# Two-layer attention trunk: compressed, selected, windowed, then sink attention, with gates

A Trainium2 kernel in Tile, and a series of changes to it. Each change is traced through the code, then its result is given.

The kernel runs two attention layers over 256 rows of width 1024, handled as two halves of 128 rows. The sync queue loads weights into `wraw` tiles, and `split_w` turns each into a high part `wh` and a low part `wl` in F32R, so that `proj` can add three TensorE products in a PSUM bank. `q_prep` and `k_prep` apply rotation and normalisation on VectorE, ScalarE and GpSimd, and transposes through the "pt" banks fill `qTs` and the key tiles, save the compressed-key columns of `kt`, which `compress` transposes through "pz". `attend0` and `attend1` compute scores, exponentials, transposed probabilities and value products for four heads at a time, and `out_proj` adds the residual. Tile orders all of this through tracked reads and writes and through the slot counts of each tag.

## The inputs

The reference program's inputs, by name, type and shape:

~~~text
x: float32 [1, 256, 1024]
positions: int32 [1, 256]
norm_gains: float32 [2, 1024]
a_w_in: float32 [1, 1024, 3632]
a_q_gain: float32 [1, 64]
a_k_gain: float32 [1, 3, 64]
a_cmp_pos: float32 [1, 2, 32, 64]
a_cmp_w1: float32 [1, 2, 2048, 64]
a_cmp_w2: float32 [1, 2, 64, 64]
a_w_out: float32 [1, 1024, 1024]
b_w_in: float32 [1, 1024, 2304]
b_q_gain: float32 [1, 64]
b_k_gain: float32 [1, 64]
b_sinks: float32 [1, 16]
b_w_out: float32 [1, 1024, 1024]
c_w_in: float32 [0, 1024, 4112]
c_forget_bias: float32 [0, 16]
c_q_gain: float32 [0, 64]
c_k_gain: float32 [0, 64]
c_w_out: float32 [0, 1024, 1024]
~~~

## The kernel

This version passes the check below.

~~~python
from contextlib import ExitStack
import numpy as np
import concourse.bass as bass
import concourse.tile as tile
from concourse import mybir
from concourse.masks import make_identity
from concourse._compat import with_exitstack
F32 = mybir.dt.float32
F32R = mybir.dt.float32r
BF = mybir.dt.bfloat16
I32 = mybir.dt.int32
AF = mybir.ActivationFunctionType
ALU = mybir.AluOpType
AX = mybir.AxisListType
PSUM = bass.MemoryType.PSUM
T = 256
D = 1024
HD = 64
NH = 16
EPS = 1e-6
NEG = -1e30
HP, HPZ, HPS, HPT, HPQ, HPF = 200, 200, 0, 100, 250, 0
HPC, HPK = 300, 250
RSC, QLO = 'p', 'd'
WPS = ('d', 'd', 'd', 'd', 'd', 'd', 'd', 'd', 'd')
PHASES = (4, 13, 23, 29, 37, 43, 49, 55)
PSC0 = 'dp'
PSC1 = 'pp'
PSL = 'pppd'
SQE = 'aaaa'
RSK, KLO = 'p', 'dp'
OZH, QHI, KHI = 'a', 'a', 'a'
KTM = 'pd'
ZE = 'dp'
OZL, RTE, SSE = 'd', 'p', 'd'
NQS, NW1, NWARM, NRAW, NWHL, NP, NPT = 2, 4, 13, 5, 5, 10, 5
TWO_PI_1 = 6.28125
TWO_PI_2 = float((np.float32(2 * np.pi - 6.28125).view(np.int32) & np.int32(-4096)).view(np.float32))
TWO_PI_3 = float(np.float32(2 * np.pi - 6.28125 - TWO_PI_2))
INV_2PI = float(np.float32(1.0 / (2 * np.pi)))
MAGIC = 12582912.0
PI_LOW = 3.1415925
class Pool:
    def __init__(self, eng):
        self.eng = eng
    def tensor_tensor(self, out, a, b, op):
        self.eng.tensor_tensor(out, a, b, op=op)
    def tensor_scalar(self, out, a, s0, s1, op0, op1=None):
        if op1 is None:
            s1, op1 = 1.0, ALU.mult
        self.eng.tensor_scalar(out, a, s0, s1, op0=op0, op1=op1)
    def memset(self, out, value):
        self.eng.memset(out, value)
    def tensor_copy(self, out, a):
        self.eng.tensor_scalar(out, a, 1.0, 1.0, op0=ALU.mult, op1=ALU.mult)
def swap_halves(ap, n):
    p, h, d = ap.ap
    return bass.AP(tensor=ap.tensor, offset=ap.offset + 32, ap=[list(p), list(h), [-32, 2], [1, 32]])
def halves(ap):
    return ap.rearrange("p n (a b) -> p n a b", a=2)
@with_exitstack
def tile_hybrid_trunk(ctx: ExitStack, tc: tile.TileContext, x, positions, norm_gains, a_w_in, a_cmp_pos,
                      a_cmp_w2, a_w_out, b_w_in, b_w_out, small, cmp_w1, out):
    nc = tc.nc
    pool = Pool(nc.gpsimd)
    ENG = {'d': nc.vector, 'p': pool}
    xd = x[0]
    outd = out[0]
    awi, awo, bwi, bwo = a_w_in[0], a_w_out[0], b_w_in[0], b_w_out[0]
    const = ctx.enter_context(tc.tile_pool(name="const", bufs=1))
    wpool = ctx.enter_context(tc.tile_pool(name="wpool", bufs=NWHL))
    work = ctx.enter_context(tc.tile_pool(name="work", bufs=2))
    ps_s = ctx.enter_context(tc.tile_pool(name="ps_s", bufs=2, space=PSUM))
    ps_t = ctx.enter_context(tc.tile_pool(name="ps_t", bufs=2, space=PSUM))
    ps_a = ctx.enter_context(tc.tile_pool(name="ps_a", bufs=1, space=PSUM))
    def bank(name, tag="s"):
        return ps_s.tile([128, 512], F32, name=name, tag=tag)
    def banks(name, tag="acc"):
        return [bank(f"{name}{h}", tag) for h in range(2)]
    def mm(o, l, r, start, stop):
        nc.tensor.matmul(o, lhsT=l, rhs=r, start=start, stop=stop)
    warm = work.tile([128, 256], BF, name="warm", tag="sq", bufs=1)
    nc.gpsimd.memset(warm, 0.0)
    def warm_up(n):
        pw = bank("pw", "acc")
        for i in range(n):
            mm(pw[:, 0:256], warm[:, 0:128], warm, True, True)
    def load_x(name):
        xt = work.tile([128, 2, D], F32, name=name, tag="big", bufs=1)
        for h in range(2):
            nc.sync.dma_start(xt[:, h], xd[h * 128:(h + 1) * 128, :])
        return [xt[:, h] for h in range(2)]
    nload, NLOW = [0], 4
    npt = [0]
    WHS = ('aap', 'a', 'aad', 'aad', 'a', 'a', 'a', 'a', 'a')
    PTE = 'a'
    def copy_to(eng, dst, src):
        if eng == 'a':
            nc.scalar.activation(dst, src, AF.Copy)
        else:
            ENG[eng].tensor_copy(dst, src)
    def load_raw(w, k0, nk, c0, n, step=None):
        raw = wpool.tile([128, nk, n], F32, name="wraw", tag="wraw", bufs=NRAW)
        for k in range(0, nk, step or nk):
            ks = slice((k0 + k) * 128, (k0 + k + (step or nk)) * 128)
            nc.sync.dma_start(raw[:, k:k + (step or nk)], w[ks, c0:c0 + n].rearrange("(k p) n -> p k n", p=128))
        return raw
    def split_w(raw, step=None):
        wh = wpool.tile(list(raw.shape), F32R, name="wh", tag="wh")
        wl = wpool.tile(list(raw.shape), F32R, name="wl", tag="wl")
        with tc.high_priority(offset=HP if nload[0] >= NLOW else 0):
            hp_ = WHS[sum(nload[0] >= n for n in PHASES)]
            for k in range(0, raw.shape[1], step or raw.shape[1]):
                ks = slice(k, k + (step or raw.shape[1]))
                copy_to(hp_[nload[0] % len(hp_)], wh[:, ks], raw[:, ks])
            pat = WPS[sum(nload[0] >= n for n in PHASES)]
            eng = pat[nload[0] % len(pat)]
            nload[0] += 1
            cut = {'d': raw.shape[1], 'p': 0, 'b': raw.shape[1] // 2}[eng]
            cuts = [(nc.vector, slice(0, cut)), (pool, slice(cut, raw.shape[1]))]
            if step:
                cuts = [((nc.vector, pool)[k >= cut], slice(k, k + 1)) for k in range(raw.shape[1])]
            for e_, ks in cuts:
                if ks.stop > ks.start:
                    e_.tensor_tensor(wl[:, ks], raw[:, ks], wh[:, ks].bitcast(F32), op=ALU.subtract)
        return wh, wl
    def load_w(w, k0, nk, c0, n):
        return split_w(load_raw(w, k0, nk, c0, n))
    xt0 = work.tile([128, 2, D], F32, name="x", tag="big", bufs=1)
    xh = [xt0[:, h] for h in range(2)]
    grows = work.tile([16, 128], F32, name="grows", tag="rt2")
    posi = const.tile([128, 2], I32, name="posi")
    sm = work.tile([128, 432], F32, name="sm", tag="zt", bufs=1)
    first_w = []
    FK = 1
    def early(c):
        if c in "abcd":
            h, n = "abcd".index(c) // 2, "abcd".index(c) % 2
            nc.sync.dma_start(xh[h][:, 512 * n:512 * n + 512], xd[128 * h:128 * h + 128, 512 * n:512 * n + 512])
        elif c == "g":
            nc.sync.dma_start(grows, norm_gains.rearrange("l (k p) -> (l k) p", p=128))
        elif c == "p":
            nc.sync.dma_start(posi, positions.rearrange("o (h p) -> p (o h)", p=128))
        elif c == "m":
            nc.sync.dma_start(sm, bass.AP(tensor=small.tensor, offset=small.offset, ap=[[0, 128], [1, 432]]))
        else:
            n = len(first_w)
            first_w.append(load_raw(awi, 2 * n, 2, 1024, 512, 1 if n < FK else None))
    for c in 'acgwbdmpww':
        early(c)
    warm_up(NWARM)
    ident0 = work.tile([128, 128], F32, name="ident0", tag="rt1")
    make_identity(nc, ident0)
    identr = const.tile([128, 128], F32R, name="identr")
    nc.vector.tensor_copy(identr, ident0)
    ident = identr.bitcast(F32)
    gT = const.tile([128, 16], F32, name="gT")
    pg = ps_t.tile([128, 16], F32, name="pg", tag="pt")
    nc.tensor.transpose(pg, grows, ident[0:16, 0:16])
    nc.vector.tensor_copy(gT, pg)
    mask = const.tile([128, 512], F32, name="mask")
    cmask = const.tile([128, 2, 16], F32, name="cmask")
    valid = const.tile([128, 1], F32, name="valid")
    hmask = const.tile([64, 4], F32, name="hmask")
    def make_masks():
        nc.gpsimd.memset(mask, 0.0)
        nc.gpsimd.memset(cmask, 0.0)
        for c in (128, 384):
            nc.gpsimd.affine_select(out=mask[:, c:c + 128], in_=mask[:, c:c + 128], pattern=[[-1, 128]],
                                    compare_op=ALU.is_ge, fill=NEG, base=0, channel_multiplier=1)
        nc.gpsimd.affine_select(out=mask[:, 0:128], in_=mask[:, 0:128], pattern=[[1, 128]], compare_op=ALU.is_gt, fill=NEG,
                                base=0, channel_multiplier=-1)
        nc.gpsimd.affine_select(out=cmask, in_=cmask, pattern=[[128, 2], [-16, 16]], compare_op=ALU.is_ge, fill=NEG,
                                base=-31, channel_multiplier=1)
        nc.gpsimd.memset(valid, 1.0)
        nc.gpsimd.affine_select(out=valid, in_=valid, pattern=[[0, 1]], compare_op=ALU.is_ge, fill=0.0, base=-31,
                                channel_multiplier=1)
        nc.gpsimd.memset(hmask, 0.5)
        nc.gpsimd.affine_select(out=hmask, in_=hmask, pattern=[[-16, 4]], compare_op=ALU.is_ge, fill=0.0, base=0,
                                channel_multiplier=1)
        nc.gpsimd.affine_select(out=hmask, in_=hmask, pattern=[[16, 4]], compare_op=ALU.is_ge, fill=0.0, base=15,
                                channel_multiplier=-1)
    halfpi = const.tile([128, 1], F32, name="halfpi")
    nc.gpsimd.memset(halfpi, float(np.pi / 2))
    mhalf = const.tile([128, 1], F32, name="mhalf")
    nc.gpsimd.memset(mhalf, -0.5)
    def rsqrt(dst, src, a, b):
        shape = list(src.shape)
        m = work.tile(shape, F32, name="rs_m", tag="rs_m")
        y = work.tile(shape, F32, name="rs_y", tag="rs_y")
        t = work.tile(shape, F32, name="rs_t", tag="rs_t")
        nc.vector.tensor_scalar(m, src, a, b, op0=ALU.mult, op1=ALU.add)
        nc.vector.tensor_scalar(t.bitcast(I32), m.bitcast(I32), 1, None, op0=ALU.logical_shift_right)
        nc.vector.tensor_scalar(y.bitcast(I32), t.bitcast(I32), -1.0, 1597463007.0, op0=ALU.mult, op1=ALU.add)
        for i in range(3):
            nc.vector.tensor_tensor(t, y, y, op=ALU.mult)
            nc.vector.scalar_tensor_tensor(t, t, -0.5, m, op0=ALU.mult, op1=ALU.mult)
            nc.vector.scalar_tensor_tensor(dst if i == 2 else y, t, 1.5, y, op0=ALU.add, op1=ALU.mult)
    def row_rsqrt(dst, s0, s1, a):
        ss = work.tile(list(dst.shape), F32, name="rs_h", tag="rs_h")
        nc.vector.tensor_tensor(ss, s0, s1, op=ALU.add)
        rsqrt(dst, ss, a, EPS)
    def split(hi, lo, src, first, second):
        copy_to(first, hi, src)
        ENG[second].tensor_tensor(lo, src, hi.bitcast(F32), op=ALU.subtract)
    GE = 'ad'
    def norm_transpose(xt, layer, hT, h, ns=(0, 1)):
        for n in ns:
            pt = ps_t.tile([128, 4, 128], F32, name="ptn", tag="pt")
            for k in range(4):
                nc.tensor.transpose(pt[:, k], xt[:, (4 * n + k) * 128:(4 * n + k + 1) * 128], ident)
            for k in range(4):
                kk = 4 * n + k
                gk = gT[:, 8 * layer + kk:8 * layer + kk + 1]
                hi = hT[:, 0, kk, h * 128:(h + 1) * 128]
                if GE[kk % len(GE)] == 'a':
                    nc.scalar.activation(hi, pt[:, k], AF.Copy, scale=gk)
                else:
                    nc.vector.tensor_scalar(hi, pt[:, k], gk, None, op0=ALU.mult)
                nc.vector.scalar_tensor_tensor(hT[:, 1, kk, h * 128:(h + 1) * 128], pt[:, k], gk, hi.bitcast(F32),
                                               op0=ALU.mult, op1=ALU.subtract)
    def spread(r):
        rows = work.tile([128, T], F32, name="rrows", tag="rrows", bufs=1)
        ones = work.tile([128, 128], F32, name="ones", tag="rt2")
        nc.vector.memset(ones, 1.0)
        pr = ps_t.tile([128, T], F32, name="pr", tag="pt")
        for h in range(2):
            dg = work.tile([128, 128], F32, name="dg", tag="rt1")
            nc.vector.tensor_scalar(dg, ident, r[:, h:h + 1], None, op0=ALU.mult)
            mm(pr[:, h * 128:(h + 1) * 128], ones, dg, True, True)
        nc.scalar.activation(rows, pr, AF.Copy)
        return rows
    def proj(acc, hT, h, w, nk, k0):
        wh, wl = w
        for k in range(nk):
            hh = hT[:, 0, k0 + k, h * 128:(h + 1) * 128]
            hl = hT[:, 1, k0 + k, h * 128:(h + 1) * 128]
            for i, (s, m) in enumerate(((hh, wh), (hh, wl), (hl, wh))):
                mm(acc, s, m[:, k, :], k0 + k == 0 and i == 0, k0 + k == 7 and i == 2)
    def sumsq(dst, ps, n, r):
        sq = work.tile([128, n, HD], F32, name="sq", tag="sq", bufs=1)
        nc.scalar.activation(sq, ps, AF.Square, scale=r)
        ENG[SSE].tensor_reduce(dst, sq, axis=AX.X, op=ALU.add)
    def rope_terms(ps, n, h, tab, eng='d'):
        t1 = work.tile([128, n, HD], F32, name="rt1", tag="rt1")
        t2 = work.tile([128, n, HD], F32, name="rt2", tag="rt2")
        if tab is None:
            c = trig0[:, h, 2, None, None, :].to_broadcast([128, n, 2, 32])
            s = trig0[:, h, None, 0:2, :].to_broadcast([128, n, 2, 32])
        else:
            c = halves(tabc[:, h, tab:tab + 1]).to_broadcast([128, n, 2, 32])
            s = halves(tabs[:, h, tab:tab + 1]).to_broadcast([128, n, 2, 32])
        nc.vector.tensor_tensor(halves(t1), halves(ps), c, op=ALU.mult)
        ENG[eng].tensor_tensor(halves(t2), swap_halves(ps, n), s, op=ALU.mult)
        return t1, t2
    def dup(ap, n):
        return ap[:, :, None, :].to_broadcast([128, n, 2, HD])
    def heads(ap):
        return ap.rearrange("p (n d) -> p n d", d=HD)
    def q_prep(pss, tab, qTs, h0, rf, nrq):
        with tc.high_priority(offset=HPQ):
            ssq = work.tile([128, 2, 8], F32, name="qssq", tag="qssq")
            ts = [rope_terms(pss[h], 8, h, tab, 'd') for h in range(2)]
            for h in range(2):
                sumsq(ssq[:, h], pss[h], 8, rf[:, h:h + 1])
            for h in range(2):
                t1, t2 = ts[h]
                ENG[RTE].tensor_tensor(t1, t1, t2, op=ALU.add)
                qs = work.tile([128, 8, 2, HD], F32R, name="qs", tag="qs", bufs=NQS)
                split(qs[:, :, 0, :], qs[:, :, 1, :], t1, QHI, QLO)
                for b in range(2):
                    pt = ps_t.tile([128, 4, 128], F32R, name="ptq", tag="pt")
                    for i in range(4):
                        nc.tensor.transpose(pt[:, i], qs[:, 4 * b + i].rearrange("p a d -> p (a d)"), identr)
                    nc.scalar.activation(qTs[h][:, h0 + 4 * b:h0 + 4 * b + 4, :], pt, AF.Copy)
            root = work.tile([128, 2, 8], F32, name="qr", tag="qr")
            pool.tensor_scalar(ssq, ssq, 1.0, HD * EPS, op0=ALU.mult, op1=ALU.add)
            pool.tensor_tensor(root, ssq, mhalf[:, :, None].to_broadcast([128, 2, 8]), op=ALU.pow)
            pool.tensor_scalar(nrq[:, :, h0:h0 + 8], root, -1.0, 1.0, op0=ALU.mult, op1=ALU.mult)
    def k_prep(pss, ng, tab, kt, c0, rf):
        with tc.high_priority(offset=HPK):
            ssq = work.tile([128, 2, ng], F32, name="kssq", tag="kssq")
            r = work.tile([128, 2, ng], F32, name="kr", tag="kr")
            for h in range(2):
                sumsq(ssq[:, h], pss[h], ng, rf[:, h:h + 1])
            ts = [rope_terms(pss[h], ng, h, tab, 'd') for h in range(2)]
            pool.tensor_scalar(ssq, ssq, 1.0 / HD, EPS, op0=ALU.mult, op1=ALU.add)
            pool.tensor_tensor(r, ssq, mhalf[:, :, None].to_broadcast([128, 2, ng]), op=ALU.pow)
            for h in range(2):
                t1, t2 = ts[h]
                ENG[RTE].tensor_tensor(t1, t1, t2, op=ALU.add)
                ENG[RSK].tensor_tensor(t1, t1, r[:, h, :, None].to_broadcast([128, ng, HD]), op=ALU.mult)
                kp = work.tile([128, 2, ng, 2, HD], F32R, name="kp", tag="qs", bufs=NQS)
                for part in range(2):
                    ks = kp[:, part]
                    if part == 0:
                        if KHI == 'a':
                            nc.scalar.activation(ks, dup(t1, ng), AF.Copy)
                        else:
                            for a in range(2):
                                ENG[KHI].tensor_copy(ks[:, :, a], t1)
                    else:
                        for a in range(2):
                            ENG[KLO[a]].tensor_tensor(ks[:, :, a], t1, kp[:, 0, :, a].bitcast(F32), op=ALU.subtract)
                    pt = ps_t.tile([128, ng, 128], F32R, name="ptk", tag="pt")
                    for g in range(ng):
                        nc.tensor.transpose(pt[:, g], ks[:, g].rearrange("p a d -> p (a d)"), identr)
                    nc.scalar.activation(kt[:, part, :, c0[h]:c0[h] + 128], pt, AF.Copy)
    def z_gate(hT, wd, c0, zt, g, rows):
        pz = ps_a.tile([128, 2, T], F32, name="pz", tag="pz")
        for c in range(2):
            w = load_w(wd, 0, 8, c0 + 128 * (2 * g + c), 128)
            for k in range(8):
                sh, sl = w[0][:, k, :], w[1][:, k, :]
                for i, (s, m) in enumerate(((sh, hT[:, 0, k]), (sh, hT[:, 1, k]), (sl, hT[:, 0, k]))):
                    mm(pz[:, c], s, m, c == 0 and k == 0 and i == 0, c == 1 and k == 7 and i == 2)
        th = work.tile([128, 2, T], F32, name="zth", tag="zth", bufs=1)
        with tc.high_priority(offset=HPZ):
            zg = zt[:, 2 * g:2 * g + 2, :]
            nc.vector.tensor_tensor(zg, pz, rows[:, None, :].to_broadcast([128, 2, T]), op=ALU.mult)
            nc.scalar.activation(th, zg, AF.Tanh, scale=0.5)
            if ZE[g % len(ZE)] == 'd':
                nc.vector.scalar_tensor_tensor(zg, th, 1.0, zg, op0=ALU.add, op1=ALU.mult)
            else:
                nc.gpsimd.tensor_scalar(th, th, 1.0, 1.0, op0=ALU.add, op1=ALU.mult)
                nc.gpsimd.tensor_tensor(zg, th, zg, op=ALU.mult)
    def blocks2(ap):
        return ap.rearrange("p (b t) -> p b t", b=2)
    def scores(p, s, mk, nr, floor, nm, total):
        nc.vector.tensor_tensor_reduce(out=p, in0=s, in1=mk, scale=nr, scalar=floor, op0=ALU.add, op1=ALU.min,
                                       accum_out=nm)
        nc.scalar.activation(p, p, AF.Exp, scale=-1.0, bias=nm, accum_out=total)
    def finish_unit(po, zt, h, g4, oz):
        if g4 == 3 and h == 1 and 1:
            zs = zt[:, 6:8, 128:256]
            hi, lo = oz[:, 0, 6:8, :], oz[:, 1, 6:8, :]
            of = work.tile([128, 2, 128], F32, name="of", tag="of")
            nc.vector.scalar_tensor_tensor(hi, po, 0.5, zs, op0=ALU.mult, op1=ALU.mult)
            nc.vector.scalar_tensor_tensor(of, po, 0.5, zs, op0=ALU.mult, op1=ALU.mult)
            nc.vector.tensor_tensor(lo, of, hi.bitcast(F32), op=ALU.subtract)
            return
        of = work.tile([128, 2, 128], F32, name="of", tag="of")
        nc.vector.scalar_tensor_tensor(of, po, 0.5, zt[:, 2 * g4:2 * g4 + 2, h * 128:(h + 1) * 128], op0=ALU.mult,
                                       op1=ALU.mult)
        split(oz[:, 0, 2 * g4:2 * g4 + 2, :], oz[:, 1, 2 * g4:2 * g4 + 2, :], of, OZH, OZL)
    def pv(po, blocks, last):
        for i, (v, ptb) in enumerate(reversed(blocks)):
            pr = ptb.rearrange("p (a b) t -> p a b t", b=2)
            for par in range(2):
                mm(po[64 * par:64 * par + 64], v, pr[:, :, par, :], i == 0, last and i == len(blocks) - 1)
    def transpose_p(srcs):
        pt = ps_t.tile([128, 4, 128], F32, name="ptp", tag="pt")
        for i, s in enumerate(srcs):
            nc.tensor.transpose(pt[:, i], s, ident)
        sb = work.tile([128, 4, 128], F32, name="ptsb", tag="ptsb", bufs=NPT)
        with tc.high_priority(offset=HPT):
            copy_to(PTE[npt[0] % len(PTE)], sb, pt)
            npt[0] += 1
        return sb
    def out_proj(oz, w, xt, sq_out, last):
        ws = {}
        pys = [banks("pya", "acc"), banks("pyb", "s")]
        acc = [[pys[n][h] for n in range(2)] for h in range(2)]
        KM = 3
        if last:
            tail = ps_a.tile([128, 256], F32, name="tail", tag="pz")
        order = [(kk, n, h) for n in range(2) for kk in range(KM) for h in range(2)]
        order += [(kk, n, h) for h in range(2) for n in range(2) for kk in range(KM, 4)]
        for kk, n, h in order:
            if (kk, n) not in ws:
                ws[kk, n] = load_w(w, 2 * kk, 2, 512 * n, 512)
            wh, wl = ws[kk, n]
            for k in range(2):
                sh, sl = oz[h][:, 0, 2 * kk + k, :], oz[h][:, 1, 2 * kk + k, :]
                if last and h == 1 and n == 1:
                    continue
                for i, (s, m) in enumerate(((sh, wh), (sh, wl), (sl, wh))):
                    mm(acc[h][n], s, m[:, k, :], kk == 0 and k == 0 and i == 0, kk == 3 and k == 1 and i == 2)
            if last and h == 1 and n == 1:
                for q in range(2):
                    for k in range(2):
                        sh, sl = oz[h][:, 0, 2 * kk + k, :], oz[h][:, 1, 2 * kk + k, :]
                        for i, (s, m) in enumerate(((sh, wh), (sh, wl), (sl, wh))):
                            mm(tail if q else acc[h][n][:, 0:256], s, m[:, k, 256 * q:256 * q + 256],
                               kk == 0 and k == 0 and i == 0, kk == 3 and k == 1 and i == 2)
            if kk == 3:
                sl_ = slice(512 * n, 512 * (n + 1))
                if last:
                    for c0, c1, src in (((512, 768, acc[h][n][:, 0:256]), (768, 1024, tail)) if h == 1 and n == 1
                                        else ((512 * n, 512 * n + 512, acc[h][n]),)):
                        nc.vector.tensor_tensor(xt[h][:, c0:c1], src, xt[h][:, c0:c1], op=ALU.add)
                        nc.sync.dma_start(outd[h * 128:(h + 1) * 128, c0:c1], xt[h][:, c0:c1])
                else:
                    nc.vector.tensor_tensor(xt[h][:, sl_], acc[h][n], xt[h][:, sl_], op=ALU.add)
                    sq = work.tile([128, 512], F32, name="xsq", tag="sq", bufs=1)
                    nc.scalar.activation(sq, xt[h][:, sl_], AF.Square, accum_out=sq_out[:, n, h:h + 1])
    hT = work.tile([128, 2, 8, T], F32R, name="hT", tag="hT", bufs=1)
    r0 = const.tile([128, 2], F32, name="r0")
    r0h = const.tile([128, 2], F32, name="r0h")
    r1 = const.tile([128, 2], F32, name="r1")
    nrq0 = const.tile([128, 2, NH], F32, name="nrq0")
    nrq1 = const.tile([128, 2, NH], F32, name="nrq1")
    with tc.high_priority(offset=1000):
        for n in range(2):
            for h in range(2):
                norm_transpose(xh[h], 0, hT, h, (n,))
    def row_factors():
        sq = work.tile([128, 2, D], F32, name="x2", tag="oz")
        s2 = work.tile([128, 4], F32, name="ss2", tag="sqs")
        for h in range(2):
            for n in range(2):
                xs, so = xh[h][:, 512 * n:512 * n + 512], s2[:, 2 * h + n:2 * h + n + 1]
                if SQE[2 * h + n] == 'a':
                    nc.scalar.activation(sq[:, h, 512 * n:512 * n + 512], xs, AF.Square, accum_out=so)
                else:
                    nc.vector.tensor_tensor_reduce(out=sq[:, h, 512 * n:512 * n + 512], in0=xs, in1=xs, scale=1.0,
                                                   scalar=0.0, op0=ALU.mult, op1=ALU.add, accum_out=so)
        row_rsqrt(r0, s2[:, 0:4:2], s2[:, 1:4:2], 1.0 / D)
        nc.vector.tensor_scalar(r0h, r0, 0.5, None, op0=ALU.mult)
    rows0 = []
    sinks = const.tile([128, NH], F32, name="sinks")
    kgain0 = const.tile([64, HD], F32, name="kgain0")
    posf = const.tile([128, 2], F32, name="posf")
    trig0 = const.tile([128, 2, 3, 32], F32, name="trig0")
    tabc = const.tile([128, 2, 6, HD], F32, name="tabc")
    tabs = const.tile([128, 2, 6, HD], F32, name="tabs")
    nsink = const.tile([128, NH], F32, name="nsink")
    def rope_tables(cp):
        trig = cp.tile([128, 2, 3, 32], F32, name="trig")
        gains = sm[:, 0:384].rearrange("p (g d) -> p g d", d=HD)
        inv_freq = sm[:, 384:416]
        eng = ENG['p']
        nc.vector.tensor_copy(posf, posi)
        ang = work.tile([128, 2, 32], F32, name="ang", tag="rt1")
        for h in range(2):
            eng.tensor_scalar(ang[:, h], inv_freq, posf[:, h:h + 1], None, op0=ALU.mult)
        kf = work.tile([128, 2, 32], F32, name="kf", tag="rt2")
        tm = work.tile([128, 2, 32], F32, name="tm", tag="rt1")
        eng.tensor_scalar(kf, ang, INV_2PI, MAGIC, op0=ALU.mult, op1=ALU.add)
        eng.tensor_scalar(kf, kf, -MAGIC, None, op0=ALU.add)
        for c in (TWO_PI_1, TWO_PI_2, TWO_PI_3):
            eng.tensor_scalar(tm, kf, -c, None, op0=ALU.mult)
            eng.tensor_tensor(ang, tm, ang, op=ALU.add)
        eng.tensor_scalar(ang, ang, PI_LOW, -PI_LOW, op0=ALU.min, op1=ALU.max)
        aba = work.tile([128, 2, 32], F32, name="aba", tag="rt2")
        nc.scalar.activation(trig[:, :, 1, :], ang, AF.Sin)
        nc.vector.scalar_tensor_tensor(aba, ang, -1.0, ang, op0=ALU.mult, op1=ALU.max)
        nc.scalar.activation(trig[:, :, 2, :], aba, AF.Sin, bias=halfpi, scale=-1.0)
        eng.tensor_scalar(trig[:, :, 0, :], trig[:, :, 1, :], -1.0, None, op0=ALU.mult)
        for h in range(2):
            nc.vector.tensor_scalar(trig0[:, h], trig[:, h], r0[:, h:h + 1], None, op0=ALU.mult)
        for lo, hi, tr in ((0, 4, trig0), (4, 6, trig)):
            for h in range(2):
                nc.gpsimd.tensor_tensor(halves(tabc[:, h, lo:hi]), halves(gains[:, lo:hi]),
                                        tr[:, h, 2, None, None, :].to_broadcast([128, hi - lo, 2, 32]), op=ALU.mult)
                nc.gpsimd.tensor_tensor(halves(tabs[:, h, lo:hi]), swap_halves(gains[:, lo:hi], hi - lo),
                                        tr[:, h, None, 0:2, :].to_broadcast([128, hi - lo, 2, 32]), op=ALU.mult)
        pool.tensor_copy(sinks, sm[:, 416:432])
        pool.tensor_scalar(nsink, sm[:, 416:432], -1.0, None, op0=ALU.mult)
        pool.tensor_copy(kgain0, sm[0:64, 64:128])
    kt = work.tile([128, 2, 4, 528], F32R, name="kt", tag="big", bufs=1)
    vv = const.tile([128, 2, 2, 4, HD], F32, name="vv", tag="vv")
    gate = const.tile([128, 2, 3, NH], F32, name="gate")
    vbd = const.tile([128, 4, 4, HD], F32, name="vbd", tag="vbd")
    nc.gpsimd.memset(vbd[64:128], 0.0)
    cwide = [const.tile([128, 8, 16], F32, name=f"cwide{i}") for i in range(2)]
    for i in range(2):
        nc.gpsimd.memset(cwide[i], 0.0)
    K_SLC, K_WIN = (144, 0), (272, 400)
    qTs = [work.tile([128, NH, 128], F32R, name=f"qT{h}", tag="qT") for h in range(2)]
    def queries(n):
        acc = banks("aq")
        for kk in range(4):
            w = load_w(awi, 2 * kk, 2, 512 * n, 512)
            for h in range(2):
                proj(acc[h], hT, h, w, 2, 2 * kk)
        q_prep([heads(acc[h]) for h in range(2)], 0, qTs, 8 * n, r0, nrq0)
    with tc.tile_pool(name="cmp", bufs=1) as cp:
        w2 = cp.tile([128, HD], F32, name="w2")
        posr = cp.tile([16, 2, 128], F32, name="posr", tag="hr")
        ktv = [cp.tile([128, 5, 272], F32, name=f"ktv{i}") for i in range(2)]
        for i in range(2):
            ENG[KTM[i]].memset(ktv[i], 0.0)
        acc = banks("akc")
        for kk in range(4):
            w = split_w(first_w[kk], 1 if kk < FK else None) if kk < len(first_w) else load_w(awi, 6, 2, 1024, 512)
            for h in range(2):
                proj(acc[h], hT, h, w, 2, 2 * kk)
        for c in 'mrt':
            {'r': row_factors, 't': lambda: rope_tables(cp), 'm': make_masks, 's': lambda: rows0.append(spread(r0))}[c]()
        nc.sync.dma_start(w2, a_cmp_w2[0].rearrange("i e d -> (i e) d"))
        nc.sync.dma_start(posr, a_cmp_pos[0].rearrange("i (j a) d -> j i (a d)", a=2))
        for i in range(2):
            pp = ps_t.tile([128, 16], F32, name="pp", tag="pt")
            nc.tensor.transpose(pp, posr[:, i], ident[0:16, 0:16])
            nc.vector.tensor_copy(ktv[i][:, 4, 0:32:2], pp)
        for h in range(2):
            kd = cp.tile([128, 2, 4, 2, HD], F32, name="kd", tag="kd", bufs=1)
            kc = acc[h][:, 0:256].rearrange("p (g d) -> p g d", d=HD)
            vc = acc[h][:, 256:512].rearrange("p (g d) -> p g d", d=HD)
            t1, t2 = rope_terms(kc, 4, h, None, 'd')
            for a in range(2):
                pool.tensor_tensor(kd[:, 0, :, a, :], t1, t2, op=ALU.add)
            nc.scalar.activation(kd[:, 1], dup(vc, 4), AF.Copy, scale=r0[:, h:h + 1])
            for i in range(2):
                pt = ps_t.tile([128, 4, 128], F32, name="ptc", tag="pt")
                for g in range(4):
                    nc.tensor.transpose(pt[:, g], kd[:, i, g].rearrange("p a d -> p (a d)"), ident)
                nc.scalar.activation(ktv[i][0:64, 0:4, 128 * h:128 * h + 128], pt[0:64], AF.Copy)
                s = 1 - h
                nc.scalar.activation(ktv[i][64:128, 0:4, 128 * h + s - 1:128 * h + 127], pt[64:128, :, s:128],
                                     AF.Copy)
        w1 = []
        def load_w1():
            w1.append(work.tile([128, 2, 16, HD], F32, name="w1", tag="zt", bufs=1))
            nc.sync.dma_start(w1[0], cmp_w1)
        def keys_selected():
            acc = banks("aks", "s")
            for kk in range(4):
                w = load_w(awi, 2 * kk, 2, 1536, 512)
                for h in range(2):
                    proj(acc[h], hT, h, w, 2, 2 * kk)
            k_prep([heads(acc[h][:, 0:256]) for h in range(2)], 4, 2, kt, K_SLC, r0)
            for h in range(2):
                nc.scalar.activation(vv[:, 0, h], acc[h][:, 256:512].rearrange("p (g d) -> p g d", d=HD), AF.Copy,
                                     scale=r0[:, h:h + 1])
        def keys_window():
            acck = banks("akw")
            for k0 in (0, 4):
                w = load_w(awi, k0, 4, 2048, 256)
                for h in range(2):
                    proj(acck[h][:, 0:256], hT, h, w, 4, k0)
            accv = banks("avw", "s")
            for k0, nk in ((0, 3), (3, 3), (6, 2)):
                w = load_w(awi, k0, nk, 2304, 304)
                for h in range(2):
                    proj(accv[h][:, 0:304], hT, h, w, nk, k0)
            k_prep([heads(acck[h][:, 0:256]) for h in range(2)], 4, 3, kt, K_WIN, r0)
            for h in range(2):
                nc.scalar.activation(vv[:, 1, h], accv[h][:, 0:256].rearrange("p (g d) -> p g d", d=HD), AF.Copy,
                                     scale=r0[:, h:h + 1])
                gt = work.tile([128, 48], F32, name="gt", tag="gt", bufs=1)
                nc.scalar.activation(gt, accv[h][:, 256:304], AF.Tanh, scale=r0h[:, h:h + 1])
                nc.vector.tensor_scalar(gate[:, h].rearrange("p a b -> p (a b)"), gt, 0.5, 0.5, op0=ALU.mult, op1=ALU.add)
            nc.vector.tensor_scalar(gate[:, 0, 0, :], gate[:, 0, 0, :], valid, None, op0=ALU.mult)
        def compress():
            with tc.high_priority(offset=HPC):
                ph = ps_a.tile([128, 5, 16], F32, name="ph", tag="pa")
                for j in range(16):
                    for i in range(2):
                        mm(ph[64 * i:64 * i + 64], w1[0][:, i, j, :], ktv[i][:, :, 2 * j:2 * j + 241:16], j == 0, j == 15)
                hb = cp.tile([128, 1], F32, name="hb")
                nc.vector.tensor_copy(hb, ph[:, 4, 0:1])
                hx = cp.tile([128, 4, 16], F32, name="hx")
                nc.vector.tensor_scalar(hx, ph[:, 0:4, :], hb, None, op0=ALU.add)
                hs = cp.tile([128, 4, 16], F32, name="hs")
                nc.vector.tensor_tensor(hs, hx, hx, op=ALU.mult)
                nc.vector.tensor_scalar(hs, hs, 0.044715, 1.0, op0=ALU.mult, op1=ALU.add)
                nc.vector.tensor_tensor(hs, hs, hx, op=ALU.mult)
                nc.scalar.activation(hs, hs, AF.Tanh, scale=float(np.sqrt(2.0 / np.pi)))
                nc.vector.scalar_tensor_tensor(hx, hs, 1.0, hx, op0=ALU.add, op1=ALU.mult)
                pk = ps_a.tile([64, HD], F32, name="pk", tag="pz")
                mm(pk, hx[0:64].rearrange("p g c -> p (g c)"), w2[0:64], True, True)
                kcm = cp.tile([64, HD], F32, name="kcm")
                kcs = cp.tile([64, HD], F32, name="kcs")
                ssq = cp.tile([64, 1], F32, name="cssq")
                r = cp.tile([64, 1], F32, name="cr")
                nc.scalar.activation(kcm, pk, AF.Copy, scale=0.5)
                nc.scalar.activation(kcs, kcm, AF.Square, accum_out=ssq)
                pool.tensor_scalar(ssq, ssq, 1.0 / HD, EPS, op0=ALU.mult, op1=ALU.add)
                pool.tensor_tensor(r, ssq, mhalf[0:64], op=ALU.pow)
                nc.vector.scalar_tensor_tensor(kcm, kcm, r, kgain0, op0=ALU.mult, op1=ALU.mult)
                kp = cp.tile([64, 2, 2, HD], F32R, name="kp", tag="hr")
                kdup = kcm[:, None, :].to_broadcast([64, 2, HD])
                nc.vector.tensor_copy(kp[:, 0], kdup)
                nc.vector.tensor_tensor(kp[:, 1], kdup, kp[:, 0].bitcast(F32), op=ALU.subtract)
                pt = ps_a.tile([128, 2, 64], F32R, name="ptkc", tag="pz")
                for part in range(2):
                    nc.tensor.transpose(pt[:, part], kp[:, part].rearrange("p a d -> p (a d)"), identr[0:64, 0:64])
                for part in range(2):
                    nc.vector.tensor_copy(kt[:, part, :, 128:144], pt[:, part].rearrange("p (g c) -> p g c", c=16))
                hr = cp.tile([128, 4, 4, 16], F32, name="hr", tag="kd")
                nc.vector.tensor_copy(hr[64:128], hx[64:128, :, None, :].to_broadcast([64, 4, 4, 16]))
                pvc = ps_a.tile([64, 4, HD], F32, name="pvc", tag="pa")
                for g in range(4):
                    mm(pvc[:, g], hr[64:128, g].rearrange("p a b -> p (a b)"), w2[64:128], True, True)
                for a in range(4):
                    nc.vector.tensor_scalar(vbd[0:64, :, a, :], pvc, hmask[:, a:a + 1], None, op0=ALU.mult)
        if not rows0:
            rows0.append(spread(r0))
        load_w1()
        for step in 'wns':
            {'s': keys_selected, 'w': keys_window, 'n': compress, 'q': lambda: queries(0)}[step]()
    att = ctx.enter_context(tc.tile_pool(name="att", bufs=2))
    zt = work.tile([128, 8, T], F32, name="zt", tag="zt", bufs=1)
    ozs = [work.tile([128, 2, 8, 128], F32R, name=f"oz{h}", tag="oz") for h in range(2)]
    def zs0(g):
        z_gate(hT, awi, 2608, zt, g, rows0[0])
    def attend0(g):
        for h in range(2):
            qT, oz = qTs[h], ozs[h]
            nb = h + 1
            nm = att.tile([128, 4, 2], F32, name="nm", tag="nm", bufs=4)
            sums = att.tile([128, 4, 3], F32, name="sums", tag="sums", bufs=4)
            cw = cwide[h]
            cs = cw[:, 0:4]
            ps = []
            for i in range(4):
                hd = 4 * g + i
                nr = nrq0[:, h, hd:hd + 1]
                p = att.tile([128, 2, nb, 128], F32, name="p", tag="p", bufs=NP)
                ps.append(p)
                if h == 0:
                    s = bank("s0")
                    for part in range(2):
                        mm(s[:, 0:272], qT[:, hd, :], kt[:, part, g, 128:400], part == 0, part == 1)
                    nc.vector.scalar_tensor_tensor(cs[:, i, :], s[:, 0:16], nr, cmask[:, 0], op0=ALU.mult,
                                                   op1=ALU.subtract)
                    svs = [s[:, 16:144], s[:, 144:272]]
                    mks = [mask[:, 128:256]] * 2
                else:
                    svs, mks = [], [blocks2(mask[:, 128:384]), blocks2(mask[:, 256:512])]
                    for m in range(2):
                        s = bank(f"s{m + 1}")
                        w = (272, 256)[m]
                        for part in range(2):
                            mm(s[:, 0:w], qT[:, hd, :], kt[:, part, g, 272 * m:272 * m + w], part == 0, part == 1)
                        svs.append(s[:, 0:288].rearrange("p (b t) -> p b t", b=2)[:, :, 0:128] if m == 0
                                   else blocks2(s[:, 0:256]))
                        if m == 0:
                            nc.vector.scalar_tensor_tensor(cs[:, i, :], s[:, 128:144], nr, cmask[:, 1], op0=ALU.mult,
                                                           op1=ALU.subtract)
                for m in range(2):
                    pm = p[:, m, 0] if h == 0 else p[:, m]
                    scores(pm, svs[m], mks[m], nr, 3e38, nm[:, i, m:m + 1], sums[:, i, m + 1:m + 2])
            cm = att.tile([128, 4], F32, name="cm", tag="cm")
            nc.vector.tensor_reduce(cm, cs, axis=AX.X, op=ALU.min)
            nc.vector.tensor_tensor(cs, cs, cm[:, :, None].to_broadcast([128, 4, 16]), op=ALU.subtract)
            nc.scalar.activation(cs, cs, AF.Exp, scale=-1.0)
            nc.vector.tensor_reduce(sums[:, :, 0], cs, axis=AX.X, op=ALU.add)
            rg = att.tile([128, 4, 3], F32, name="rg", tag="rg")
            nc.vector.reciprocal(rg, sums)
            nc.vector.tensor_tensor(rg, rg, gate[:, h, :, 4 * g:4 * g + 4].rearrange("p m i -> p i m"), op=ALU.mult)
            nc.vector.tensor_tensor(cs, cs, rg[:, :, 0:1].to_broadcast([128, 4, 16]), op=ALU.mult)
            for i in range(4):
                for m in range(2):
                    pm = ps[i][:, m].rearrange("p b t -> p (b t)")
                    ENG[(PSC0, PSC1)[h][m]].tensor_scalar(pm, pm, rg[:, i, m + 1:m + 2], None, op0=ALU.mult)
            ptc = ps_t.tile([128, 128], F32, name="ptcs", tag="pt")
            nc.tensor.transpose(ptc, cw.rearrange("p a b -> p (a b)"), ident)
            pcs = att.tile([128, 128], F32, name="pcs", tag="pcs")
            nc.vector.tensor_copy(pcs, ptc)
            po = ps_a.tile([128, 2, 128], F32, name="po", tag="pa")
            blocks = []
            for m in range(2):
                for b in range(nb):
                    kb = (b, 1 - b)[m == 0] if h == 1 else 0
                    blocks.append((vv[:, m, kb, g, :], transpose_p([ps[i][:, m, b] for i in range(4)])))
            pv(po, blocks, False)
            for pr in range(2):
                mm(po[:, pr], vbd[:, g, :, :].rearrange("p a d -> p (a d)")[:, 128 * pr:128 * pr + 128], pcs,
                   False, pr == 1)
            finish_unit(po, zt, h, g, oz)
    for step in 'q0 z0 a0 q1 z1 a1 z2 a2 z3 a3'.split():
        {'q': queries, 'z': zs0, 'a': attend0}[step[0]](int(step[1:]))
    sqs = work.tile([128, 2, 2], F32, name="sqs1", tag="sqs")
    xh = load_x("x1")
    out_proj(ozs, awo, xh, sqs, False)
    hT = work.tile([128, 2, 8, T], F32R, name="hT1", tag="hT", bufs=1)
    with tc.high_priority(offset=200):
        for h in range(2):
            norm_transpose(xh[h], 1, hT, h)
    row_rsqrt(r1, sqs[:, 0], sqs[:, 1], 1.0 / D)
    for h in range(2):
        for tb in (tabc, tabs):
            pool.tensor_scalar(tb[:, h, 4:6], tb[:, h, 4:6], r1[:, h:h + 1], None, op0=ALU.mult)
    rows1 = spread(r1)
    kt1 = const.tile([128, 2, 2, T], F32R, name="kt1", tag="vbd")
    v1 = const.tile([128, 2, 2, HD], F32, name="v1", tag="vv")
    qTs = [work.tile([128, NH, 128], F32R, name=f"qTb{h}", tag="qT") for h in range(2)]
    def queries1(n):
        acc = banks("aqb")
        order = [(kk, h) for h in range(2) for kk in range(4)] if n == 0 else [(kk, h) for kk in range(4) for h in range(2)]
        ws = {}
        for kk, h in order:
            if kk not in ws:
                ws[kk] = load_w(bwi, 2 * kk, 2, 512 * n, 512)
            proj(acc[h], hT, h, ws[kk], 2, 2 * kk)
        q_prep([heads(acc[h]) for h in range(2)], 4, qTs, 8 * n, r1, nrq1)
    def keys1():
        acc = banks("akv1", "s")
        wk = [load_w(bwi, k0, 4, 1024, 256) for k0 in (0, 4)]
        for kk in range(2):
            for h in range(2):
                proj(acc[h][:, 0:256], hT, h, wk[kk], 4, 4 * kk)
        k_prep([heads(acc[h][:, 0:128]) for h in range(2)], 2, 5, kt1, (0, 128), r1)
        for h in range(2):
            nc.scalar.activation(v1[:, h], heads(acc[h][:, 128:256]), AF.Copy, scale=r1[:, h:h + 1])
    zt = work.tile([128, 8, T], F32, name="zt1", tag="zt", bufs=1)
    ozs = [work.tile([128, 2, 8, 128], F32R, name=f"ozb{h}", tag="oz") for h in range(2)]
    def zs1(u):
        z_gate(hT, bwi, 1280, zt, u, rows1)
    def attend1(u):
        for h in range(2):
            qT, oz = qTs[h], ozs[h]
            nb = h + 1
            g = u // 2
            nm = att.tile([128, 4], F32, name="nm1", tag="nm", bufs=4)
            sums = att.tile([128, 4], F32, name="sums1", tag="sums", bufs=4)
            es = att.tile([128, 4], F32, name="es", tag="es")
            ps = []
            per = 4 // nb
            for a in range(nb):
                s = bank("sb")
                sv = s.rearrange("p (c k) -> p c k", k=128 * nb)
                for i in range(per):
                    j = per * a + i
                    for part in range(2):
                        mm(sv[:, i], qT[:, 4 * u + j, :], kt1[:, part, g, 0:128 * nb], i == 0 and part == 0,
                           i == per - 1 and part == 1)
                for i in range(per):
                    j = per * a + i
                    p = att.tile([128, nb, 128], F32, name="pb", tag="p", bufs=NP)
                    scores(p.rearrange("p b t -> p (b t)"), sv[:, i], mask[:, 128:256] if h == 0 else mask[:, 0:256],
                           nrq1[:, h, 4 * u + j:4 * u + j + 1], nsink[:, 4 * u + j:4 * u + j + 1], nm[:, j:j + 1], sums[:, j:j + 1])
                    ps.append(p)
            nc.vector.tensor_tensor(es, sinks[:, 4 * u:4 * u + 4], nm, op=ALU.add)
            nc.scalar.activation(es, es, AF.Exp)
            rg = att.tile([128, 4], F32, name="rg1", tag="rg")
            nc.vector.tensor_tensor(rg, sums, es, op=ALU.add)
            nc.vector.reciprocal(rg, rg)
            for i in range(4):
                pm = ps[i].rearrange("p b t -> p (b t)")
                ENG[PSL[i]].tensor_scalar(pm, pm, rg[:, i:i + 1], None, op0=ALU.mult)
            po = ps_a.tile([128, 2, 128], F32, name="po1", tag="pa")
            pv(po, [(v1[:, b, g, :], transpose_p([ps[i][:, b] for i in range(4)])) for b in range(nb)], True)
            finish_unit(po, zt, h, u, oz)
    for step in 'q0 k0 z0 a0 q1 z1 a1 z2 a2 z3 a3'.split():
        {'q': queries1, 'k': lambda n: keys1(), 'z': zs1, 'a': attend1}[step[0]](int(step[1:]))
    out_proj(ozs, bwo, xh, None, True)
_INS = ['x', 'positions', 'norm_gains', 'a_w_in', 'a_cmp_pos', 'a_cmp_w2', 'a_w_out', 'b_w_in', 'b_w_out']
def kernel(**inputs):
    import numpy as _np
    import concourse.bacc as _bacc
    import concourse.tile as _tile
    from concourse import mybir as _mybir
    from concourse.bass_utils import run_bass_kernel_spmd as _run
    f32 = _np.float32
    g = _np.concatenate([_np.asarray(inputs['a_q_gain']), _np.asarray(inputs['a_k_gain'])[0],
                         _np.asarray(inputs['b_q_gain']), _np.asarray(inputs['b_k_gain'])], axis=0)
    inv_freq = (10000.0 ** (-_np.arange(32, dtype=_np.float64) * 2.0 / 64)).astype(f32)
    small = _np.concatenate([g.reshape(-1), inv_freq, _np.asarray(inputs['b_sinks']).reshape(-1)])[None]
    cmp_w1 = _np.asarray(inputs['a_cmp_w1'])[0].reshape(2, 16, 128, HD).transpose(2, 0, 1, 3)
    laid = {'small': small, 'cmp_w1': cmp_w1}
    nc = _bacc.Bacc("TRN2", target_bir_lowering=False, num_devices=1)
    arrays, args = {}, []
    for name in _INS + list(laid):
        a = _np.ascontiguousarray(laid[name] if name in laid else inputs[name])
        arrays[f"in_{name}_dram"] = a
        args.append(nc.dram_tensor(f"in_{name}_dram", a.shape, _mybir.dt.from_np(a.dtype), kind="ExternalInput").ap())
    out = nc.dram_tensor("out_0_dram", (1, T, D), F32, kind="ExternalOutput").ap()
    with _tile.TileContext(nc, schedule_with_timeline_sim=True) as tc:
        tile_hybrid_trunk(tc, *args, out)
    r = _run(nc, [arrays], core_ids=[0])
    return r.results[0]["out_0_dram"]
~~~

## The check

Each version is built for the chip and then run in the instruction-level simulator with its race detector on. The run must end, and the outputs must be finite and agree with the reference within bounds. A version can fail by a data race (a PSUM bank conflict among them), a semaphore race, a deadlock, NaN or inf, wrong values, a read of memory that it has not written, or a refusal by the build. The simulator fills memory that was never written with NaN and refuses most reads of bytes that still belong to an earlier tile. Tile gives a tile its slot at its first write; tiles of one tag take their slots in the order in which the code first writes them, while other ready work may be reordered; a deadlock over slots is found when the kernel is built.

## Change 1, to the kernel above

~~~diff
--- before.py
+++ after.py
@@ -22,7 +22,6 @@
 HP, HPZ, HPS, HPT, HPQ, HPF = 200, 200, 0, 100, 250, 0
 HPC, HPK = 300, 250
 RSC, QLO = 'p', 'd'
-WPS = ('d', 'd', 'd', 'd', 'd', 'd', 'd', 'd', 'd')
 PHASES = (4, 13, 23, 29, 37, 43, 49, 55)
 PSC0 = 'dp'
 PSC1 = 'pp'
@@ -33,7 +32,7 @@
 KTM = 'pd'
 ZE = 'dp'
 OZL, RTE, SSE = 'd', 'p', 'd'
-NQS, NW1, NWARM, NRAW, NWHL, NP, NPT = 2, 4, 13, 5, 5, 10, 5
+NQS, NW1, NWARM, NRAW, NWHL, NP, NPT = 2, 4, 13, 8, 7, 10, 5
 TWO_PI_1 = 6.28125
 TWO_PI_2 = float((np.float32(2 * np.pi - 6.28125).view(np.int32) & np.int32(-4096)).view(np.float32))
 TWO_PI_3 = float(np.float32(2 * np.pi - 6.28125 - TWO_PI_2))
@@ -100,30 +99,23 @@
         else:
             ENG[eng].tensor_copy(dst, src)
     def load_raw(w, k0, nk, c0, n, step=None):
-        raw = wpool.tile([128, nk, n], F32, name="wraw", tag="wraw", bufs=NRAW)
+        raw = wpool.tile([128, nk, n], F32R, name="wraw", tag="wraw", bufs=NRAW)
         for k in range(0, nk, step or nk):
             ks = slice((k0 + k) * 128, (k0 + k + (step or nk)) * 128)
-            nc.sync.dma_start(raw[:, k:k + (step or nk)], w[ks, c0:c0 + n].rearrange("(k p) n -> p k n", p=128))
+            nc.sync.dma_start(raw[:, k:k + (step or nk)],
+                              w[ks, c0:c0 + n].rearrange("(k p) n -> p k n", p=128).bitcast(F32R))
         return raw
     def split_w(raw, step=None):
         wh = wpool.tile(list(raw.shape), F32R, name="wh", tag="wh")
-        wl = wpool.tile(list(raw.shape), F32R, name="wl", tag="wl")
         with tc.high_priority(offset=HP if nload[0] >= NLOW else 0):
             hp_ = WHS[sum(nload[0] >= n for n in PHASES)]
-            for k in range(0, raw.shape[1], step or raw.shape[1]):
-                ks = slice(k, k + (step or raw.shape[1]))
-                copy_to(hp_[nload[0] % len(hp_)], wh[:, ks], raw[:, ks])
-            pat = WPS[sum(nload[0] >= n for n in PHASES)]
-            eng = pat[nload[0] % len(pat)]
+            cuts = [slice(k, k + (step or raw.shape[1])) for k in range(0, raw.shape[1], step or raw.shape[1])]
+            for ks in cuts:
+                copy_to(hp_[nload[0] % len(hp_)], wh[:, ks], raw[:, ks].bitcast(F32))
+            for ks in cuts:
+                nc.vector.tensor_tensor(raw[:, ks], raw[:, ks].bitcast(F32), wh[:, ks].bitcast(F32), op=ALU.subtract)
             nload[0] += 1
-            cut = {'d': raw.shape[1], 'p': 0, 'b': raw.shape[1] // 2}[eng]
-            cuts = [(nc.vector, slice(0, cut)), (pool, slice(cut, raw.shape[1]))]
-            if step:
-                cuts = [((nc.vector, pool)[k >= cut], slice(k, k + 1)) for k in range(raw.shape[1])]
-            for e_, ks in cuts:
-                if ks.stop > ks.start:
-                    e_.tensor_tensor(wl[:, ks], raw[:, ks], wh[:, ks].bitcast(F32), op=ALU.subtract)
-        return wh, wl
+        return wh, raw
     def load_w(w, k0, nk, c0, n):
         return split_w(load_raw(w, k0, nk, c0, n))
     xt0 = work.tile([128, 2, D], F32, name="x", tag="big", bufs=1)
~~~

The change makes `wraw` tiles F32R, loads them by a sync-queue DMA whose DRAM source is bitcast to F32R, writes the low part in place over `raw`, drops `wl`, and sets `NRAW` to 8 and `NWHL` to 7. Two things are to be checked: whether the sync queue may carry a DMA with an F32R destination, and whether every `wh` copy reads `raw` before the subtraction overwrites it.

`early` walks `'acgwbdmpww'`, and its first `w` calls `load_raw(awi, 2 * n, 2, 1024, 512, 1 if n < FK else None)` with n = 0. The DMA there is issued by `nc.sync`. Its destination is a slice of `raw`, now an F32R tile, and its source ends in `.bitcast(F32R)`.

The Trainium skill, page "DMA: Bandwidth & Descriptors", states that a cast during a DMA belongs to GpSimd's software path alone. It adds that a float32r source is read as float32, so a float32r destination always casts. The source's bitcast makes the two names equal but leaves the cast in place. The sync queue may not carry this transfer, and the build stops at this first weight load, before any `split_w` is traced.

In `split_w` one loop over `cuts` issues every copy into `wh`, and a second loop issues the subtractions into the same slices of `raw`. Each subtraction overwrites what its copy read, so Tile orders it behind that copy. This place holds, but the build never reaches it.

Verdict: the build refuses it.

Result: the version was refused by the build.

~~~text
ValueError: only gpsimd can initiate dmas that cast (dtypes that differ, or float32r to float32r), but attempted to cast in_=AP(tensor=DRamTensorHandle(name='in_a_w_in_dram', shape=VecI64([1, 1024, 3632]), dtype=dt.float32r, base_partition=0, manual_sbuf_range=None, manual_base_name=None, donated_from=None), offset=1024, ap=[[3632, 128], [464896, 1], [1, 512]], const_val=None, runtime_checks=(), dep_tracking_offset=None) to out=AP(tensor=Tile(name='wraw_82', shape=VecI64([128, 2, 512]), dtype=dt.float32r, base_partition=0, manual_sbuf_range=None, manual_base_name=None, donated_from=None), offset=0, ap=[[1024, 128], [512, 1], [1, 512]], const_val=None, runtime_checks=(), dep_tracking_offset=None)
  line 755, in kernel: tile_hybrid_trunk(tc, *args, out)
  line 142, in tile_hybrid_trunk: early(c)
[cut]
~~~

## Change 2, to the kernel above

~~~diff
--- before.py
+++ after.py
@@ -343,11 +343,11 @@
         nc.vector.scalar_tensor_tensor(of, po, 0.5, zt[:, 2 * g4:2 * g4 + 2, h * 128:(h + 1) * 128], op0=ALU.mult,
                                        op1=ALU.mult)
         split(oz[:, 0, 2 * g4:2 * g4 + 2, :], oz[:, 1, 2 * g4:2 * g4 + 2, :], of, OZH, OZL)
-    def pv(po, blocks, last):
-        for i, (v, ptb) in enumerate(reversed(blocks)):
+    def pv(po, blocks, first):
+        for i, (v, ptb) in enumerate(blocks):
             pr = ptb.rearrange("p (a b) t -> p a b t", b=2)
             for par in range(2):
-                mm(po[64 * par:64 * par + 64], v, pr[:, :, par, :], i == 0, last and i == len(blocks) - 1)
+                mm(po[64 * par:64 * par + 64], v, pr[:, :, par, :], first and i == 0, i == len(blocks) - 1)
     def transpose_p(srcs):
         pt = ps_t.tile([128, 4, 128], F32, name="ptp", tag="pt")
         for i, s in enumerate(srcs):
~~~

The change replaces the `last` parameter of `pv` with `first`, walks `blocks` forwards instead of reversed, makes the start flag depend on the new parameter, and leaves the stop flag to the block index alone. Two things are to be checked: whether the first matmul into each half of `po` carries start=True for the value each caller passes, and whether the `vbd` matmuls in `attend0` still add to the sums `pv` leaves in `po`.

`attend0` calls `pv(po, blocks, False)` and `attend1` passes True. With False, `first and i == 0` is False for every `i` and `par`, and the `vbd` matmuls also pass False. No matmul into `attend0`'s `po` therefore starts a group.

`po` takes the single "pa" slot that `pvc` held in `compress`. There, four matmuls with start=True wrote 64 columns each on partitions 0 to 63. By the Trainium skill's page "PSUM — Partial Sum Buffer", each start clears the bank's written bits over the quadrants it writes, then sets those of its own columns. After `g` = 3, columns 192 to 255 remain set. In `attend0(0)`, `h` = 0, the first `pv` matmul covers all 256 columns of `po[0:64]` and adds on those 64, which reads `pvc`'s bytes. The simulator refuses that read, and a chip would add the stale sums.

On a chip the `vbd` matmuls would still accumulate: `pv` leaves every column's bit set, and an early stop flag clears nothing. They would add onto sums already wrong.

Verdict: it reads memory that it has not written, or goes out of bounds.

Result: the version read memory that it had not written, or went out of bounds.

~~~text
RuntimeError: Attempt to read data for psum tensor po_1075 (id: 46) accessed memory that's potentially conflicting with
  - pvc_680 (line 584, id: 27)
~~~

## Change 3, to the kernel above

~~~diff
--- before.py
+++ after.py
@@ -33,7 +33,7 @@
 KTM = 'pd'
 ZE = 'dp'
 OZL, RTE, SSE = 'd', 'p', 'd'
-NQS, NW1, NWARM, NRAW, NWHL, NP, NPT = 2, 4, 13, 5, 5, 10, 5
+NQS, NW1, NWARM, NRAW, NWHL, NP, NPT = 2, 4, 13, 5, 5, 11, 3
 TWO_PI_1 = 6.28125
 TWO_PI_2 = float((np.float32(2 * np.pi - 6.28125).view(np.int32) & np.int32(-4096)).view(np.float32))
 TWO_PI_3 = float(np.float32(2 * np.pi - 6.28125 - TWO_PI_2))
~~~

The change raises `NP`, the slot count of tag "p", from 10 to 11 and lowers `NPT`, the slot count of tag "ptsb", from 5 to 3. Two things are to be checked: whether the `ptsb` tiles that `attend0` must hold before `pv` can release one fit in `NPT` slots, and whether the pools fit in SBUF with the larger "p" tag.

For `h` = 1, `attend0` has `nb` = 2, so `blocks` collects four `transpose_p` results before `pv` is called, each in its own `ptsb` tile. `pv` walks `reversed(blocks)`: its matmuls at `i` = 0 read block 3, and `i` = 1, 2, 3 read blocks 2, 1, 0. All write the same halves of `po`, so the later ones are ordered behind `i` = 0, which carries start=True.

`NPT` is 3. In `attend0(0)` the `h` = 0 unit needs two slots and releases them through its own `pv`. At `h` = 1, blocks 0, 1 and 2 then take all three. The ScalarE copy for block 3 waits for a slot. A slot returns only after a matmul at `i` = 1, 2 or 3, those wait for `i` = 0, and `i` = 0 waits for block 3's copy. The circle is closed. Block 3's `ptp` also keeps one of the two "pt" slots, and the next unit's first `ptp`, whose copy waits for a `ptsb` slot too, keeps the other.

Space is no obstacle: a "p" and a `ptsb` tile are 2 KiB each, so `att` gains 2 KiB and `work` gives up 4 KiB.

Verdict: it deadlocks.

Result: the version deadlocked.

~~~text
DeadlockException: Deadlock detected!
Tile x1_2131 (needed by I-2132, InstDMACopy from kernel.py::91) is waiting for a slot of tag 'big' of pool 'work' (bufs=1); all of that tag's slots are held by kt_191.
Tile ptsb_1198 (needed by I-1199, InstActivation from kernel.py::99) is waiting for a slot of tag 'ptsb' (without tag= or offset=, a tile's tag is its name) of pool 'work' (bufs=3); all of that tag's slots are held by ptsb_1177, ptsb_1184, ptsb_1191.
Tile ptp_1472 (needed by I-1473, InstMatmult from kernel.py::354) is waiting for a slot of tag 'pt' of pool 'ps_t' (bufs=2); all of that tag's slots are held by ptp_1193, ptp_1465.
Tile s2_1759 (needed by I-1760, InstMatmult from kernel.py::81) is waiting for a slot of tag 's' of pool 'ps_s' (bufs=2); all of that tag's slots are held by s0_1698, s1_1755.
[cut]
~~~

## Change 4, to the kernel above

~~~diff
--- before.py
+++ after.py
@@ -33,7 +33,7 @@
 KTM = 'pd'
 ZE = 'dp'
 OZL, RTE, SSE = 'd', 'p', 'd'
-NQS, NW1, NWARM, NRAW, NWHL, NP, NPT = 2, 4, 13, 5, 5, 10, 5
+NQS, NW1, NWARM, NRAW, NWHL, NP, NPT = 2, 4, 13, 8, 7, 10, 5
 TWO_PI_1 = 6.28125
 TWO_PI_2 = float((np.float32(2 * np.pi - 6.28125).view(np.int32) & np.int32(-4096)).view(np.float32))
 TWO_PI_3 = float(np.float32(2 * np.pi - 6.28125 - TWO_PI_2))
~~~

The change raises `NRAW` from 5 to 8 and `NWHL` from 5 to 7, giving more slots to the `wraw`, `wh` and `wl` tags. Two things are to be checked: whether `wpool` at these counts fits in a partition of SBUF beside `const`, `work` and `cmp` or `att`, and whether the loads running further ahead still release `wraw` slots in the order the code writes them.

A `wraw` tile is at most 1024 F32 values per partition (2 × 512, 4 × 256 or 8 × 128), which is 4 KiB, and `wh` and `wl` match it. The counts 8, 7 and 7 make `wpool` 22 × 4 = 88 KiB, where 15 tiles took 60 KiB.

`const` holds at least 17 KiB: `tabc` and `tabs` 6, `vv` 4, `vbd` 4, `mask` 2 and `cwide` 1. `work` needs 16.5 for "big", 16 each for `hT`, "qT" and "oz", 10 for `ptsb`, 8 each for "qs" and "zt", 4 each for "rt1" and "rt2", 2 each for "sq", "zth" and "of", and 1 for "rrows": 105.5 KiB before the small tags. The Trainium skill's page "SBUF — State Buffer" gives about 208 KiB usable per partition. After `const` and `wpool`, at most 103 KiB remain, so `work` cannot be placed, and `cmp` and `att` never come into question.

Release order is untouched: the only readers of a `wraw` slot are its `wh` copy and its subtraction, and neither waits for a later load. The build ends over space.

Verdict: the build refuses it.

Result: the version was refused by the build.

~~~text
ValueError: Not enough space for pool "work" with 106.375 kb per partition, max_allocated=0 in MemoryType.SB. There was 100.125 kb per partition left
  Pool allocated at kernel.py:72
  line 763, in kernel: tile_hybrid_trunk(tc, *args, out)
~~~

## Change 5, to the kernel above

~~~diff
--- before.py
+++ after.py
@@ -33,7 +33,7 @@
 KTM = 'pd'
 ZE = 'dp'
 OZL, RTE, SSE = 'd', 'p', 'd'
-NQS, NW1, NWARM, NRAW, NWHL, NP, NPT = 2, 4, 13, 5, 5, 10, 5
+NQS, NW1, NWARM, NRAW, NWHL, NP, NPT = 2, 4, 13, 5, 5, 11, 4
 TWO_PI_1 = 6.28125
 TWO_PI_2 = float((np.float32(2 * np.pi - 6.28125).view(np.int32) & np.int32(-4096)).view(np.float32))
 TWO_PI_3 = float(np.float32(2 * np.pi - 6.28125 - TWO_PI_2))
~~~

The change raises `NP`, the slot count of tag "p", from 10 to 11 and lowers `NPT`, the slot count of tag "ptsb", from 5 to 4. Two things are to be checked: whether all `ptsb` tiles that one `pv` call in `attend0` needs at once fit in `NPT` slots, and whether the `att` and `work` pools together stay within SBUF.

In `attend0` the `h` = 1 unit has `nb` = 2, and its loops over `m` and `b` append four blocks, each with one `ptsb` tile. `pv` then begins with the last block, so all four must be written before its first matmul. With `NPT` = 4 they fit exactly. The two tiles of the preceding `h` = 0 unit are read only by that unit's own `pv`, which needs nothing from `h` = 1, so their slots return. The next unit's first `ptsb` waits for this unit's `pv`, which by then has every input. `attend1` collects at most two blocks.

A `ptsb` tile `[128, 4, 128]` is 2 KiB per partition, and the largest "p" tile `[128, 2, 2, 128]` is also 2 KiB. `work` shrinks by 2 KiB and `att`, opened behind it, grows by 2 KiB. `const`, `wpool`, `work` and `att` now take about 19.7, 60, 104.4 and 23.6 KiB, 207.7 in all, the same sum as the printed kernel's 19.7, 60, 106.4 and 21.6. While `cmp` is open, `work` is 2 KiB smaller and `cmp` unchanged. Both places hold.

Verdict: it passes the check.

Result: the version passed the check.
